# A change to a kernel

A Trainium2 kernel in raw Bass. Each change is traced through the code before it is run; then its result is given, and at the end why.

## The inputs

From the reference program:

~~~python
D_MODEL = 1024
BATCH = 1
SEQ = 256
DEPTH = 2
PLE_DIM = 256
SC_WIDTH = 512
SC_CONV = 3
GLA_HEADS = 4
GLA_DK = 64
GLA_DV = 128
GLA_GATE_RANK = 16
GLA_TAU = 16.0
GLA_CHUNK = 64
MLA_HEADS = 4
MLA_NOPE = 128
MLA_ROPE = 64
MLA_V = 128
MLA_Q_RANK = 256
MLA_KV_RANK = 128
ROPE_THETA = 10000.0
Q_BLOCK = 128
N_GROUPS = 8
EXPERTS_PER_GROUP = 8
N_EXPERTS = N_GROUPS * EXPERTS_PER_GROUP
TOP_K = 2
EXPERT_HIDDEN = 256
MOE_BLOCK = 128
DN_ALPHA = (2 * DEPTH) ** 0.25
DN_BETA = (8 * DEPTH) ** -0.25
LN_EPS = 1e-5
RMS_EPS = 1e-6
GLA_QK = GLA_HEADS * GLA_DK
GLA_VW = GLA_HEADS * GLA_DV
MLA_QK = MLA_NOPE + MLA_ROPE
MLA_VW = MLA_HEADS * MLA_V
IN_SPLIT_SIZES = (SC_WIDTH, SC_WIDTH, SC_WIDTH,
                  GLA_QK, GLA_QK, GLA_VW, GLA_GATE_RANK, GLA_VW,
                  MLA_Q_RANK, MLA_KV_RANK, MLA_ROPE,
                  D_MODEL, D_MODEL, D_MODEL)
BR_WIDTH = SC_WIDTH + GLA_VW + MLA_VW
kernel_name = "hybrid_conv_gla_mla_hmoe_deepnorm"
~~~

The reference program's inputs, by name, type and shape:

~~~text
x: float32 [1, 256, 1024]
p: float32 [2, 1, 256, 256]
positions: int32 [1, 256]
ln0_g: float32 [1024]
ln0_b: float32 [1024]
w_in: float32 [2, 1024, 6608]
w_conv: float32 [2, 3, 512]
w_gla_gate: float32 [2, 16, 256]
b_gla_gate: float32 [2, 256]
gla_norm_g: float32 [2, 128]
mla_q_norm_g: float32 [2, 256]
mla_kv_norm_g: float32 [2, 128]
w_uq: float32 [2, 256, 768]
w_ukv: float32 [2, 128, 1024]
w_br: float32 [2, 1536, 1024]
w_o: float32 [2, 1024, 1024]
ln1_g: float32 [2, 1024]
ln1_b: float32 [2, 1024]
w_grp: float32 [2, 1024, 8]
b_grp: float32 [2, 8]
w_exp: float32 [2, 1024, 8, 8]
b_exp: float32 [2, 8, 8]
w_gate: float32 [2, 64, 1024, 256]
w_up: float32 [2, 64, 1024, 256]
w_down: float32 [2, 64, 256, 1024]
ln2_g: float32 [2, 1024]
ln2_b: float32 [2, 1024]
w_ple_gate: float32 [2, 1024, 1024]
b_ple_gate: float32 [2, 1024]
w_ple_up: float32 [2, 256, 1024]
ln3_g: float32 [2, 1024]
ln3_b: float32 [2, 1024]
~~~

## The kernel

This version passes the check below. Parts that the changes do not touch are left out, as marked.

~~~python
from contextlib import ExitStack
import numpy as np
import concourse.bass as bass
from concourse import mybir
F32 = mybir.dt.float32
I32 = mybir.dt.int32
U32 = mybir.dt.uint32
ALU = mybir.AluOpType
ACT = mybir.ActivationFunctionType
AX = mybir.AxisListType
D, SEQ, DEPTH, PLE = 1024, 256, 2, 256
T, K = SEQ // 128, D // 128
# ... lines 13 to 16 left out
NG, EPG, NE, HID = 8, 8, 64, 256
# ... lines 18 to 20 left out
NLG = NG + NE
# ... lines 22 to 29 left out
RING = 12
SLOT = 2048
GROUPS = NE // 4
OVER = 16
ALLG = GROUPS + OVER // 4
# ... lines 35 to 52 left out
UNITS = ["lat0", "lat1", "gr0", "gr1", "gqk0", "gqk1", "gv0", "gv1", "uq", "ukv", "ab0", "ab1", "ac0", "ac1",
# ... lines 54 to 57 left out
MOE0 = len(UNITS)
MOE_UNITS = ALLG * 12
TAIL = ["p", "pup", "pgw00", "pgw01", "pgw10", "pgw11", "bple", "ln2", "ln3"]
TAIL0 = MOE0 + MOE_UNITS
PER_LAYER = TAIL0 + len(TAIL)
OVERG = OVER // 4
MID = GROUPS // 2
LAST_DOWN = range(MOE0 + 12 * (ALLG - 1) + 8, MOE0 + 12 * ALLG)
SIG, MERGED, EARLY, LATE, XSLOT = RING + 1, RING, RING + 2, RING + 8, RING + 9
SLOTS = RING + 10
def split_runs(slots):
    runs, n = [], 0
    for end in (4, 8, 10, 12):
        while n < end:
            m, step = n + 1, None
            while m < end and XSLOT not in (slots[m - 1], slots[m]) and (slots[m] < RING) == (slots[n] < RING):
                d = slots[m] - slots[m - 1]
# ... lines 75 to 77 left out
            runs.append((n, m))
            n = m
    return runs
def loaded_singly(s, n):
    return s == 0 or (s == 1 and n < 10) or MID <= s < MID + OVERG or (s == ALLG - 1 and n >= 8)
def plan():
    order, last, landings, over_landings, layers = list(range(RING)), {}, {}, {}, []
    last[order[-1]], landings[order[-1]] = 0, 1
    for L in range(DEPTH):
        r = [order[(MOE0 + i) % RING] for i in range(RING)]
# ... lines 88 to 90 left out
        runs = [split_runs(gate[i] + up[i] + down[i]) for i in range(2)]
        slots = [order[q % RING] for q in range(MOE0)]
        for s in range(ALLG):
            slots += gate[s % 2] + up[s % 2] + down[s % 2]
        slots += [r[0], r[1], r[2], r[3], r[4], r[5], r[7], r[8], r[9]]
        prev, land, over = [], [], []
        for i in range(RING, SLOTS):
            last[i] = None
        for q, slot in enumerate(slots):
            prev.append(last.get(slot))
            last[slot] = 1 + L * PER_LAYER + q
            table = over_landings if MOE0 + 12 * MID <= q < MOE0 + 12 * (MID + OVERG) else landings
            s, n = divmod(q - MOE0, 12)
            if 0 <= s < ALLG:
                n0, n1 = next(run for run in runs[s % 2] if run[0] <= n < run[1])
                leader = slots[q - n + n0]
                if n == n0 or loaded_singly(s, n):
# ... lines 108 to 110 left out
                if n == n1 - 1:
                    land[q - n + n0], over[q - n + n0] = land[q], over[q]
# ... lines 113 to 118 left out
        layers.append(dict(slots=slots, prev=prev, land=land, over=over, carried=carried, runs=runs))
    return layers
PLAN = plan()
SMALL_LOADS = 17
IDLE = {"first LayerNorm": 2, "first x": 1, "first xT": 0, "router": 0, "second LayerNorm": 6, "last hidden": 4, "last weights": 1, "last down": 1}
ROUND_LINKS, OVER_LINKS, TABLE_LINKS = 0, 0, 15
PAIRS = (MID - 2) // 2
def build(nc, a):
    ctx = ExitStack()
    with ctx:
        def sb(name, shape, dt=F32):
            return ctx.enter_context(nc.sbuf_tensor(name, shape, dt))
        def sem(name):
            return ctx.enter_context(nc.semaphore(name))
# ... lines 133 to 140 left out
        iota = sb("iota", [128, NE])
# ... lines 142 to 251 left out
        NR = 4 * (ALLG + 1)
        rankx = v2(area(T * NR), T, NR)
        wx = v2(area(T * NR), T, NR)
        by_group = v2(0, T, NE)
        nov = v2(area(NE), NE)
        cum = v2(area(NE), NE)
        ov = v2(area(4 * OVER), 4, OVER)
        cnt = v2(area(NE), NE)
# ... lines 260 to 278 left out
        ps = ctx.enter_context(nc.psum_tensor("ps", [128, 8, 512], F32))
        full = [sem(f"job_full{p}") for p in range(4)]
        free = [sem(f"job_free{p}") for p in range(4)]
        leaders = {layer["slots"][MOE0 + 12 * s + n0] for layer in PLAN for s in range(2) for n0, n1 in layer["runs"][s]}
        landed = {i: sem(f"landed{i}") for i in range(SLOTS) if i < RING or i in leaders}
        over_landed = {i: sem(f"over_landed{i}") for i in sorted(leaders)}
        ring_free = sem("ring_free")
# ... lines 286 to 299 left out
            "ya_ready max0_ready exp0_ready "
            "soft0_ready max1_ready exp1_ready soft1_ready o_squares "
            "xp0_ready xp_ready gexp_ready etop_ready over_ready table_ready "
            "alpha_ready acc_begun router_sums_ready "
            "first_rv silu_ready_rs cs_ready ang_ready").split()}
        dve_steps = sem("dve_steps")
        for n in DVE_STEPS:
            ev[n] = dve_steps
        ws_ready, xs_ready = sem("weight_sums"), sem("x_sums")
        rv_full, rv_read = sem("rv_products"), sem("rv_products_read")
        cx_full, cx_read = sem("cx_products"), sem("cx_products_read")
        product_full, product_read = sem("product_full"), sem("product_read")
        branch_full, branch_read = sem("branch_products"), sem("branch_products_read")
        branch_ws, ys_ready = sem("branch_weight_sums"), sem("y_sums")
        sig_ready = sem("sig_ready")
        gate_summed, merged_ready = sem("gate_summed"), sem("merged_ready")
        sig_used, pgs_sig = sem("sig_used"), sem("ple_sigmoid")
        P_ready, gathered, xg_a, xg_d = sem("P_ready"), sem("gathered"), sem("xg_by_act"), sem("xg_by_dve")
        pwt_full, pwt_ready = sem("pwt_full"), sem("pwt_ready")
        h_full, silu_ready, h_ready = sem("h_full"), sem("silu_ready"), sem("h_ready")
        ht_full, ht_ready = sem("ht_full"), sem("ht_ready")
        y_low, y_full, y_ready, y_high = sem("y_low_full"), sem("y_full"), sem("y_ready"), sem("y_high")
        combined, last_parts = sem("combined"), sem("last_down_third_quarter")
        last_quarter, low_combined = sem("last_down_quarter"), sem("low_combined")
        out_done = sem("out_done")
        last_half, out_half = sem("last_half"), sem("out_half")
        last_low = sem("last_product_low")
        passed = sem("waits_passed")
        power_in, power_out = sem("power_in"), sem("power_out")
        eps_added, mixed = sem("eps_added"), sem("mixed")
        second_logits, first_P = sem("second_logits"), sem("first_P")
        gathered_low = sem("gathered_low")
        first_half, first_evicted, last_gain = sem("first_x_low_normalised"), sem("first_xT_evicted"), sem("last_gain_in_psum")
        wo_low, gain_ready, x1T_low = sem("last_output_low"), sem("gain_in_psum"), sem("x1T_first_copied")
# ... lines 334 to 339 stand in the diff
            n = JOBS.index(name)
            return n % 4, len([j for j in JOBS[n % 4:n:4] if j != "none"])
        def pair(name):
            p = job(name)[0]
            return ps[:, 2 * p:2 * p + 2, :].rearrange("p a b -> p (a b)")
        def half(name, i):
            return ps[:, 2 * job(name)[0] + i, :]
        def place(h):
            return 2 * (h % 2) + h // 2
        def block_of(t, h):
            return 4 * (h % 2) + 2 * t + h // 2
        def wait_full(eng, name, L):
            p, i = job(name)
            eng.wait_ge(full[p], L * JOBS_OF[p] + (i + 1))
        def wait_free(eng, name, L):
            p, i = job(name)
            eng.wait_ge(free[p], L * JOBS_OF[p] + (i + 1))
        def wait_read(eng, name, L):
            p, i = job(name)
            eng.wait_ge(free[p], L * JOBS_OF[p] + (i + 2))
        def unit_pos(name):
            return UNITS.index(name) if name in UNITS else TAIL0 + TAIL.index(name)
        def slot_ap(i):
            if i < RING:
                return ring[:, i, :]
            if i == XSLOT:
                return x.rearrange("p t d -> p (t d)")
            o = slot0 + SLOT * (i - RING)
            return S[:, o:o + SLOT]
        def run_ap(slots):
            step = slots[1] - slots[0] if len(slots) > 1 else 1
            if slots[0] < RING:
                return ring[:, slots[0]:slots[-1] + 1:step, :]
            if slots[0] == XSLOT:
                return slot_ap(XSLOT).unsqueeze(1)
            o = RING
            return v2(slot0, 9, SLOT)[:, slots[0] - o:slots[-1] - o + 1:step, :]
        def run_of(L, s, n):
            return next(run for run in PLAN[L]["runs"][s % 2] if run[0] <= n < run[1])
        def leader_of(L, s, n):
            return PLAN[L]["slots"][MOE0 + 12 * s + run_of(L, s, n)[0]]
        def unit(name, L):
            return slot_ap(PLAN[L]["slots"][unit_pos(name)])
        def wait_unit(eng, name, L):
            q = unit_pos(name)
            eng.wait_ge(landed[PLAN[L]["slots"][q]], 16 * PLAN[L]["land"][q])
        def wait_ln3(eng, L):
            if L:
                wait_unit(eng, "ln3", L - 1)
            else:
                eng.wait_ge(landed[PLAN[0]["carried"]], 16)
# ... lines 391 to 395 left out
        def alone(eng):
            eng.sem_inc(passed, 1)
# ... lines 398 to 406 left out
        def power(L, what, t=0):
# ... lines 408 to 411 left out
        def _(sp):
            def issue(q, L, src, dst):
                wait_slot(q, L)
                sp.dma_start(dst, src).then_inc(landed[PLAN[L]["slots"][q]], 16)
            def wait_slot(q, L):
                slot, prev = PLAN[L]["slots"][q], PLAN[L]["prev"][q]
                if prev is not None:
                    sp.wait_ge(ring_free, prev + 1)
# ... lines 420 to 430 left out
                elif slot >= RING:
                    reader = unit_pos("wbr_b1" if slot == LATE else f"gate_{BRANCHES[-1]}01")
                    sp.wait_ge(ring_free, 1 + L * PER_LAYER + reader + 1)
            def w_rows(w, L, r0, nk, c0, nc_):
                return w[L:L + 1, r0:r0 + 128 * nk, c0:c0 + nc_].rearrange("l (k p) n -> p (l k) n", p=128)
            def rows_unit(q, L, w, r0, nk, c0, nc_):
                dst = slot_ap(PLAN[L]["slots"][q])[:, 0:nk * nc_].rearrange("p (k n) -> p k n", k=nk)
                issue(q, L, w_rows(w, L, r0, nk, c0, nc_), dst)
            def small_loads(L):
# ... lines 440 to 454 left out
                sp.dma_start(br[:, NG:NLG], a["b_exp"][L:L + 1, :].to_broadcast([128, NE])).then_inc(small, 16)
# ... lines 456 to 460 left out
            for L in range(DEPTH):
                for q, name in enumerate(UNITS):
                    if q == 4:
                        if L == 0:
                            sp.dma_start(slot_ap(PLAN[0]["carried"]), a["ln0"].rearrange("g d -> (g d)").unsqueeze(0)
                                         .to_broadcast([128, 2 * D])).then_inc(landed[PLAN[0]["carried"]], 16)
# ... lines 467 to 482 left out
                    elif name == "ln1":
                        issue(q, L, a["ln1"][L:L + 1, :, :].rearrange("l g d -> l (g d)")
                              .to_broadcast([128, 2 * D]), slot_ap(PLAN[L]["slots"][q]))
                def load(s, n, count, experts, arrived, step=None, skipped=0):
                    q, w = MOE0 + 12 * s + n, (a["w_gate"], a["w_up"], a["w_down"])[n // 4]
                    if loaded_singly(s, n) and PLAN[L]["prev"][q] is None:
                        wait_slot(q, L)
                    else:
                        last_reader = max(PLAN[L]["prev"][q:q + count]) + 1 - skipped
                        sp.wait_ge(ring_free, last_reader if step is None else step + last_reader)
                    alone(sp)
                    src = w[bass.ds(experts[n % 4], count), :, :]
                    src = src.rearrange("e (p k) n -> p e (k n)", k=K if n < 8 else 2)
                    sp.dma_start(run_ap(PLAN[L]["slots"][q:q + count]), src).then_inc(arrived[leader_of(L, s, n)], 16)
                def load_part(m, part, g=None, skipped=0):
                    s = m if m < MID else m + OVERG
                    if g is None:
                        experts = [L * NE + 4 * m + j for j in range(4)]
                    else:
                        experts = [g * 8 + (L * NE + 4 * m + j) for j in range(4)]
                    for n in part:
                        n0, n1 = run_of(L, s, n)
                        if loaded_singly(s, n):
                            load(s, n, 1, experts, landed, None, skipped)
                        elif n == n0:
                            load(s, n, n1 - n0, experts, landed, None if g is None else g * 24, skipped)
                def load_gate_by_halves(m):
                    experts = L * NE + 4 * m
                    for h in range(2):
                        for n0, n1 in [run for run in PLAN[L]["runs"][m % 2] if run[0] < 4]:
                            q = MOE0 + 12 * m + n0
                            if h == 0:
                                sp.wait_ge(half_gate, L + 1)
                            else:
                                sp.wait_ge(ring_free, max(PLAN[L]["prev"][q:q + n1 - n0]) + 1)
                            alone(sp)
                            src = a["w_gate"][experts + n0:experts + n1, :, :].rearrange("e (p k) n -> p e (k n)", k=K)
                            c = slice(1024 * h, 1024 * h + 1024)
                            sp.dma_start(run_ap(PLAN[L]["slots"][q:q + n1 - n0])[:, :, c], src[:, :, c]).then_inc(
                                early_gate if h == 0 else landed[leader_of(L, m, n0)], 16)
                GATE, UP, GATE_UP, DOWN_LO, DOWN_HI = range(4), range(4, 8), range(8), range(8, 10), range(10, 12)
                def load_pairs(m, first=0):
# ... lines 525 to 548 stand in the diff
                        for uu in range(2):
                            es = [sp.value_load(oe[0:1, bass.ds(g * 8 + (4 * uu + j), 1)], min_val=0, max_val=NE - 1)
                                  for j in range(4)]
                            for n in range(12):
                                load(MID + uu, n, 1, [e + L * NE for e in es], over_landed, g * 24)
# ... lines 554 to 568 stand in the diff
                            wait_slot(LAST_DOWN[n], L)
                        slot, e = PLAN[L]["slots"][LAST_DOWN[n]], L * NE + 4 * (GROUPS - 1) + n
                        src = a["w_down"][e:e + 1, :, :].rearrange("e (p c) n -> p c (e n)", c=2)
                        sp.dma_start(slot_ap(slot)[:, D * c + o:D * c + o + size], src[:, c, o:o + size]).then_inc(
                            landed[leader_of(L, ALLG - 1, 8 + n)] if c == 0 else (last_quarter if o else last_parts), 16)
                for i, name in enumerate(TAIL):
                    q = TAIL0 + i
                    if name in ("ln2", "ln3"):
                        issue(q, L, a[name][L:L + 1, :, :].rearrange("l g d -> l (g d)")
                              .to_broadcast([128, 2 * D]), slot_ap(PLAN[L]["slots"][q]))
                    elif name == "p":
                        rows_unit(q, L, a["p"], 0, T, 0, PLE)
                    elif name == "pup":
                        rows_unit(q, L, a["w_ple_up"], 0, 2, 0, D)
                    elif name.startswith("pgw"):
                        rows_unit(q, L, a["w_ple_gate"], 512 * int(name[4]), 4, 512 * int(name[3]), 512)
                    elif name == "bple":
                        issue(q, L, a["b_ple_gate"][L:L + 1, :].to_broadcast([128, D]),
                              slot_ap(PLAN[L]["slots"][q])[:, 0:D])
            for t in range(T):
                for n in range(2):
                    sp.wait_ge(out_half, 2 * t + n + 1)
                    sp.dma_start(a["out"][0, 128 * t:128 * t + 128, 512 * n:512 * n + 512],
                                 x[:, t, 512 * n:512 * n + 512]).then_inc(out_done, 16)
            sp.wait_ge(out_done, 16 * 2 * T)
        @block.gpsimd
        def _(pool):
            for sm in (*free, x_ready):
                pool.sem_inc(sm, 1)
            n = 1
            def c(ins):
                nonlocal n
                n += 1
                ins.then_inc(pool_chain, 1)
# ... lines 603 to 632 left out
            pool.iota(iota[:, :], [[1, NE]], base=0, channel_multiplier=0, allow_small_or_imprecise_dtypes=True)
# ... lines 634 to 650 left out
        def _(pe):
# ... lines 652 to 696 left out
            def flush(ins):
                if pending[0]:
                    ins.then_inc(ring_free, pending[0])
                    pending[0] = 0
            def product(out, lhsT, rhs, more=False, signal=None):
# ... lines 702 to 707 left out
                if signal is not None:
# ... lines 709 to 735 left out
            def tm_quarter(name, unit_names, lhsT, L, t, n, between=None):
                start_job(name, L)
                for k in range(K):
# ... lines 739 to 746 left out
                    if between is not None and k in between:
# ... lines 748 to 750 left out
            keep_clock(ps[:, 7, :].rearrange("p (a n) -> p a n", a=4), IDLE["first LayerNorm"])
            pe.wait_ge(pre_vec, 16)
            pe.transpose(ps[:, 6, 0:16], ln0rows, ident[0:16, 0:16]).then_inc(ln0_full, 1)
            keep_clock(ps[:, 7, :].rearrange("p (a n) -> p a n", a=4), IDLE["first x"])
            transposes_of_x("xT", 0, 0, 0)
            pe.wait_ge(lnT_ready, 1)
            keep_clock(ps[:, 7, :].rearrange("p (a n) -> p a n", a=4), IDLE["first xT"])
            for L in range(DEPTH):
# ... lines 759 to 824 left out
                first = True
                for h in range(MH):
                    for k in range(2):
                        ins = mm(pair("qn")[:, h * SEQ:h * SEQ + SEQ], wuq[:, k, h, 0:NOPE], cqT[:, k, :],
                                 start=(k == 0), stop=(k == 1))
                        if first:
                            flush(ins)
                            first = False
# ... lines 833 to 1117 left out
                def rank_of_first_tile():
                    start_job("rank0", L)
                    once(pe, "asg0_ready", L)
                    end_job("rank0", mm(half("rank0", 0)[:, 0:NE], tri[:, :], asg[:, 0, :], start=True, stop=True))
# ... lines 1122 to 1189 left out
                pe.sem_inc(ring_free, pending[0])
                pending[0] = 0
                r, counts = half("rank", 0)[:, 0:NE], half("rank", 1)[:, 256:256 + NE]
# ... lines 1193 to 1196 left out
                end_job("rank", mm(counts, ones[:, :], asg[:, 1, :], start=False, stop=True, skip_group_check=True))
                begin_acc(1, 1).then_inc(ev["acc_begun"], 1)
                def slot_of(s, n, arrived, count, step):
                    q = MOE0 + 12 * s + n
                    n0, n1 = run_of(L, s, n)
                    if n == n0:
                        turn = 16 * PLAN[L][count][q]
                        each = 16 * (n1 - n0 if count == "over" else 1) * (1 if n < 10 else 2)
                        pe.wait_ge(arrived[leader_of(L, s, n)], turn if isinstance(step, int) else step * each + turn)
                    return slot_ap(PLAN[L]["slots"][q])
                def gather(c, pb):
                    pe.wait_ge(P_ready, c)
                    for k in range(K):
                        for t in range(T):
                            ins = mm(ps[:, k // 4, (k % 4) * 128:(k % 4) * 128 + 128], xT[:, k, 128 * t:128 * t + 128],
                                     Psel[pb][:, t, :], start=(t == 0), stop=(t == T - 1))
                        if k == 3:
                            ins.then_inc(gathered_low, 1)
                    ins.then_inc(gathered, 1)
                def gather_taken(c):
                    pe.wait_ge(xg_a, c)
                    pe.wait_ge(xg_d, c)
                def gate_up(s, arrived, count, step=0, first=False, between=None, taken=None):
                    for i in range(2):
                        w = [slot_of(s, 4 * i + j, arrived, count, step).rearrange("p (k n) -> p k n", k=K)
                             for j in range(4)]
                        for k in range(K):
                            if taken is not None and i == 0 and k % 4 == 0:
                                pe.wait_ge(xg_a if k == 0 else xg_d, taken)
                            for j in range(4):
                                ins = mm(ps[32 * j:32 * j + 32, 2, i * 256:i * 256 + 256],
                                         xgT[:, k, 32 * j:32 * j + 32], w[j][:, k, :],
                                         start=(k == 0), stop=(k == K - 1))
                                if (s, i, k, j) == (0, 0, 3, 3):
# ... lines 1231 to 1236 stand in the diff
                            ins.then_inc(ring_free, 4)
                            if between is not None:
                                between()
                    ins.then_inc(h_full, 1)
                def hidden_transposes(c):
                    pe.wait_ge(h_ready, c)
                    for cc in range(2):
                        ins = pe.transpose(ps[:, 3, 128 * cc:128 * cc + 128], hperm[:, cc, :], ident[:, :])
                        if cc == 0:
                            ins.then_inc(ring_free, 1)
                    ins.then_inc(ht_full, 1)
                def weight_transposes(c, pb):
                    pe.wait_ge(ht_ready, c)
                    pe.wait_ge(weights_ready, c)
                    for t in range(T):
                        ins = pe.transpose(ps[:, 3, 256 + 128 * t:384 + 128 * t], Pw[pb][:, t, :], ident[:, :])
                    ins.then_inc(pwt_full, 1)
                def down(s, arrived, count, step=0, parted=False):
                    if parted:
                        slots = [PLAN[L]["slots"][q] for q in LAST_DOWN]
                        w = [slot_ap(slot).rearrange("p (c n) -> p c n", c=2) for slot in slots]
                        order = [(n, cc) for cc in range(2) for n in range(2)]
                    else:
                        w = [slot_of(s, 8 + j, arrived, count, step).rearrange("p (c n) -> p c n", c=2) for j in range(4)]
                        order = [(n, cc) for n in range(2) for cc in range(2)]
                    for n, cc in order:
                        if parted and (n, cc) == (0, 0):
                            for n0, q in zip(range(8, 12), LAST_DOWN):
                                if n0 == run_of(L, s, n0)[0]:
                                    pe.wait_ge(landed[leader_of(L, s, n0)], 16 * PLAN[L]["land"][q])
                        elif parted and cc == 1:
                            pe.wait_ge((last_parts, last_quarter)[n], 64 * (L + 1))
                        for j in range(4):
                            ins = mm(ps[32 * j:32 * j + 32, n, :], hT[:, cc, 32 * j:32 * j + 32],
                                     w[j][:, cc, n * 512:n * 512 + 512], start=(cc == 0), stop=(cc == 1),
                                     skip_group_check=parted)
                            if n == 1 and cc == 1 and j == 2:
                                ins.then_inc(ring_free, 3)
# ... lines 1275 to 1279 left out
                def combine(c, alone_behind=False):
                    pe.wait_ge(y_ready, c)
                    pe.wait_ge(pwt_ready, c)
                    for t in range(T):
                        for n in range(2):
# ... lines 1285 to 1287 left out
                            if alone_behind and t == 0 and n == 0:
                                ins.then_inc(ring_free, 1)
                    ins.then_inc(combined, 1)
                def last_combine(c):
                    pe.wait_ge(y_ready, c)
                    pe.wait_ge(pwt_ready, c)
                    combination(0, 0).then_inc(ring_free, 1)
# ... lines 1295 to 1308 left out
                def section(s0, ends):
                    c0 = L * ALLG + s0
                    first = s0 == 0
                    def turn(uu, c, step, last=False):
                        gather(c + 2, (uu + 1) % 2)
                        hidden_transposes(c + 1)
                        gather_taken(c + 2)
                        if uu == 1:
                            pe.wait_ge(early_gate, 16 * sum(run[0] < 4 for layer in PLAN[:L + 1] for run in layer["runs"][0]))
                        weight_transposes(c + 1, uu % 2)
                        down(s0 + uu, landed, "land", step)
                        if last:
                            def between():
                                combine(c + 1)
                            gate_up(s0 + uu + 1, landed, "land", step, between=between)
                        else:
                            gate_up(s0 + uu + 1, landed, "land", step)
                            combine(c + 1)
                    if first:
# ... lines 1328 to 1331 left out
                    gate_up(s0, landed, "land", first=True, taken=c0 + 1)
                    with pe.Fori(0, PAIRS) as g:
                        for uu in range(2):
                            turn(uu, g * 2 + (c0 + uu), g)
                    turn(MID - 2, c0 + MID - 2, 0, ends)
# ... lines 1337 to 1342 left out
                    down(s0 + MID - 1, landed, "land", parted=ends)
# ... lines 1344 to 1349 left out
                alone(pe)
                n_over = pe.value_load(oe[0:1, OVER:OVER + 1], min_val=0, max_val=OVER)
                with pe.If(n_over > 0):
                    with pe.Fori(0, OVERG // 2) as g:
                        for uu in range(2):
                            c = g * 2 + (L * ALLG + MID + uu + 1)
                            gather(c, 0)
                            gather_taken(c)
                            gate_up(MID + uu, over_landed, "over", g, first=True)
                            hidden_transposes(c)
                            weight_transposes(c, 0)
                            down(MID + uu, over_landed, "over", g)
                            combine(c, True)
                with pe.Else():
                    pe.drain()
                    for sm in (gathered_low, gathered, pwt_full, h_full, ht_full, y_low, y_full, combined):
                        pe.sem_inc(sm, OVERG)
                section(MID + OVERG, True)
# ... lines 1368 to 1409 left out
        def _(act):
# ... lines 1411 to 1414 left out
            def copy_out(name, L, dst, src):
                wait_full(act, name, L)
                done(name, act.copy(dst, src))
# ... lines 1418 to 1444 left out
            for L in range(DEPTH):
# ... lines 1446 to 1532 left out
                act.wait_ge(xfinal, xT_turn(L, 1, 0))
                permuted(0, 0, 128).then_inc(ev["xp0_ready"], 1)
                wait_unit(act, "ln1", L)
                wait_read(act, "logit0", L)
                act.copy(pair("logit0"), unit("ln1", L)[:, 0:D]).then_inc(gain_ready, 1)
                mixed_copy(1, 0)
                act.wait_ge(x1T_low, 2 * L + 1)
                act.copy(x1T_of[1][:, 4:6, :], half("x1T1_hi", 0)[:, 0:256].rearrange("p (k n) -> p k n", k=2)).then_inc(x1T_low, 1)
                copy_out("x1T1_hi", L, x1T_of[1][:, 6:8, :], half("x1T1_hi", 1)[:, 256:512].rearrange("p (k n) -> p k n", k=2))
                act.wait_ge(second_logits, L + 1)
                once(act, "x1_half", L)
                permuted(1, 0, 64)
                act.wait_ge(xfinal, xT_turn(L, 1, 1))
                permuted(1, 64, 128).then_inc(ev["xp_ready"], 1)
                once(act, "gmax_ready", L)
                link(act.mul(rt[:, :, 16:17], rt[:, :, 0:1], -1.0))
                for t in range(T):
                    ins = act.activation(rt[:, t, 40:48], lg[:, t, 0:NG], ACT.Exp, bias=rt[:, t, 16:17],
                                         accum_out=rt[:, t, 17:18])
                ins.then_inc(ev["gexp_ready"], 1)
                once(act, "dtop_ready", L)
                link(act.mul(rt[:, :, 18:19], rt[:, :, 8:9], -1.0))
                for t in range(T):
                    ins = act.activation(rt[:, t, 19:20], rt[:, t, 9:10], ACT.Exp, bias=rt[:, t, 18:19])
                ins.then_inc(ev["etop_ready"], 1)
                def take_gather(c):
                    act.wait_ge(gathered_low, c)
                    act.copy(xgT[:, 0:4, :].rearrange("p k n -> p (k n)"), ps[:, 0, :]).then_inc(xg_a, 1)
                def take_silu(c):
                    act.wait_ge(h_full, c)
                    act.activation(silu, ps[:, 2, 0:256], ACT.Silu).then_inc(silu_ready, 1)
                def take_hidden(c):
                    act.wait_ge(ht_full, c)
                    act.copy(hT.rearrange("p c n -> p (c n)"), ps[:, 3, 0:256]).then_inc(ht_ready, 1)
# ... lines 1567 to 1580 stand in the diff
                section(0)
                once(act, "over_ready", L)
                alone(act)
                n_over = act.value_load(oe[0:1, OVER:OVER + 1], min_val=0, max_val=OVER)
                with act.If(n_over > 0):
                    with act.Fori(0, OVERG) as g:
                        c = g + (L * ALLG + MID + 1)
                        take_gather(c)
                        take_silu(c)
                        take_hidden(c)
                        take_down(c)
                with act.Else():
                    act.drain()
                    for sm in (xg_a, silu_ready, ht_ready, y_ready):
                        act.sem_inc(sm, OVERG)
                section(MID + OVERG)
                copy_out("pTr", L, pT.rearrange("p a n -> p (a n)"), pair("pTr")[:, 0:512])
                copy_out("pu0", L, pus[:, 0, :, :].rearrange("p t n -> p (t n)"), pair("pu0"))
                xT_low("x2T", L, 0, vecT[:, 33:49])
                copy_out("pu1", L, pus[:, 1, :, :].rearrange("p t n -> p (t n)"), pair("pu1"))
                xT_low("x2T", L, 1, vecT[:, 33:49])
                for t in range(T):
                    for n in range(2):
                        if (t, n) == (1, 1) and L + 1 < DEPTH:
                            xT_low("xT", L + 1, 0, lnT)
                        if (t, n) == (1, 1) and L + 1 == DEPTH:
                            act.wait_ge(last_half, 1)
                            act.activation(pgs[:, 1, 1, 0:256], pgs[:, 1, 1, 0:256], ACT.Sigmoid).then_inc(pgs_sig, 1)
                            wait_read(act, "pg11", L)
                            act.activation(pgs[:, 1, 1, 256:512], pgs[:, 1, 1, 256:512], ACT.Sigmoid).then_inc(pgs_sig, 1)
                            continue
                        wait_read(act, f"pg{t}{n}", L)
                        act.activation(pgs[:, n, t, :], pgs[:, n, t, :], ACT.Sigmoid).then_inc(pgs_sig, 1)
                        if (t, n) == (0, 1) and L + 1 == DEPTH:
# ... lines 1615 to 1617 left out
        def _(dve):
# ... lines 1619 to 1626 left out
            def ln_stats(src, t, h):
                link(dve.bn_stats(st6[:, t, h, :], src[:, t, 512 * h:512 * h + 512]))
            def moments(t):
                dve.bn_aggr(mv[:, t, :], st6[:, t, :, :]).then_inc(power_in, 1)
            def normalise_x(src, L, what, t):
                dve.wait_ge(power_out, power(L, what, t))
                dve.tensor_scalar(x[:, t, :], src[:, t, :], mv[:, t, 0:1], rstd[:, t:t + 1],
# ... lines 1634 to 1643 left out
            def rows_ln3(L):
                return rows_of("ln3", L - 1) if L else rows(PLAN[0]["carried"])
# ... lines 1646 to 1689 left out
            for L in range(DEPTH):
# ... lines 1691 to 1841 left out
                alone(dve)
# ... lines 1843 to 1846 left out
                def mask_and_max(t, name, sct, n):
                    wait_full(dve, name, L)
                    p2 = 2 * job(name)[0]
                    src = ps[:, p2:p2 + 2, 0:2 * n].rearrange("p b (h n) -> p b h n", h=2)
                    dst = sct.rearrange("p (b h) n -> p b h n", b=2)
                    if t == 1:
                        dve.tensor_copy(dst[:, :, :, 0:128], src[:, :, :, 0:128])
                    ins = dve.tensor_tensor(dst[:, :, :, n - 128:n], src[:, :, :, n - 128:n],
# ... lines 1855 to 1894 left out
                def x_sums(first):
                    if first:
# ... lines 1897 to 1902 left out
                    dve.wait_ge(xs_ready, 2 * L + (1 if first else 2))
# ... lines 1904 to 1963 left out
                def read(n, i, ins):
# ... lines 1965 to 2001 left out
                def branch_out(n, b):
# ... lines 2003 to 2010 left out
                    def merge(t, h, value, of=None):
                        out, sg = merged[:, t, 512 * h:512 * h + 512], sig[:, t, h, :]
                        ins = dve.tensor_tensor(out if n == 0 else sg, sg, value, ALU.mult)
                        if of is None:
# ... lines 2015 to 2067 left out
                for n, b in enumerate(BRANCHES):
# ... lines 2069 to 2072 left out
                    read(n, 1, dve.tensor_copy(u2, pa))
# ... lines 2074 to 2084 left out
                    read(n, 2, dve.tensor_tensor(g11, u2, pc, ALU.add))
# ... lines 2086 to 2090 left out
                    read(n, 3, dve.tensor_tensor(g11, g11, pd, ALU.add))
# ... lines 2092 to 2155 left out
                def select(t):
# ... lines 2157 to 2166 left out
                    alone(dve)
# ... lines 2168 to 2176 left out
                    alone(dve)
                    signalled("dtop_ready", t, dve.max(rt[:, t, 8:16], o))
                    alone(dve)
# ... lines 2180 to 2185 left out
                def rank(t):
# ... lines 2187 to 2190 left out
                    ins = dve.scalar_tensor_tensor(rankx[:, t, 0:NE], half(("rank0", "rank")[t], 0)[:, 0:NE], 1.0,
# ... lines 2192 to 2197 left out
                    link(dve.tensor_scalar(rankx[:, t, 0:NE], rankx[:, t, 0:NE], 1.0, None, ALU.subtract))
# ... lines 2199 to 2223 left out
                done("rank", dve.tensor_copy(cnt, half("rank", 1)[:, 256:256 + NE]))
                dve.memset(rankx[:, :, NE + OVER:NR], -1.0)
                dve.memset(wx[:, :, NE + OVER:NR], 0.0)
                wait_read(dve, "rank", L)
                dve.wait_ge(P_ready, L * ALLG + 1)
# ... lines 2229 to 2244 left out
                for t in range(T):
                    dve.tensor_scalar(wx[:, t, 0:NE], iota[:, :], rt[:, t, 25:26], rt[:, t, 23:24], ALU.is_equal, ALU.mult)
# ... lines 2247 to 2249 left out
                link(dve.tensor_tensor(wx[:, :, 0:NE], wx[:, :, 0:NE], PwT[:, 0:128].rearrange("p (t e) -> p t e", t=2), ALU.add))
                weigh_P(slice(0, 4), 0)
                def table():
                    i16 = iota[:, 0:OVER].unsqueeze(2).to_broadcast([128, OVER, NE])
                    def over_e(ap):
                        return ap.unsqueeze(1).to_broadcast([128, OVER, NE])
                    link(dve.tensor_tensor_scan(cum, ones[:, 0:NE], nov, 0.0, ALU.mult, ALU.add))
# ... lines 2257 to 2262 left out
                    signal("table_ready", dve.tensor_scalar(oe[:, 0:OVER], ov[:, 0, :], float(NE - 1), None, ALU.min))
                    link(dve.tensor_tensor(big[0], over_e(iota[:, :]),
                                           ov[:, 0, :].unsqueeze(2).to_broadcast([128, OVER, NE]), ALU.is_equal))
                    for t in range(T):
                        link(dve.tensor_tensor(big[1], big[0], over_e(rankx[:, t, 0:NE]), ALU.mult))
                        link(dve.tensor_reduce(rankx[:, t, NE:NE + OVER], big[1], AX.X, ALU.add))
                        dve.tensor_tensor(rankx[:, t, NE:NE + OVER], rankx[:, t, NE:NE + OVER], ov[:, 2, :],
                                          ALU.subtract)
                        link(dve.tensor_tensor(big[1], big[0], over_e(wx[:, t, 0:NE]), ALU.mult))
                        link(dve.tensor_reduce(wx[:, t, NE:NE + OVER], big[1], AX.X, ALU.add))
                def take_gather(c):
                    dve.wait_ge(gathered, c)
                    dve.tensor_copy(xgT[:, 4:8, :].rearrange("p k n -> p (k n)"), ps[:, 1, :]).then_inc(xg_d, 1)
                def take_hidden(c):
                    dve.wait_ge(silu_ready, c)
                    dve.tensor_tensor(hperm.rearrange("p c q -> p q c"), silu.rearrange("p (q c) -> p q c", c=2),
                                      ps[:, 2, 256:512].rearrange("p (q c) -> p q c", c=2), ALU.mult).then_inc(h_ready, 1)
# ... lines 2280 to 2282 left out
                def take_down(c):
                    dve.wait_ge(y_full, c)
                    dve.tensor_copy(ysb[:, 512:1024], ps[:, 1, :]).then_inc(y_high, 1)
# ... lines 2286 to 2291 left out
                def section(s0, m0):
                    c0 = L * ALLG + s0
                    take_gather(c0 + 1)
                    build_P(slice(4 * m0 + 4, 4 * m0 + 8), 1, c0 + 2)
                    weigh_P(slice(4 * m0 + 4, 4 * m0 + 8), 1)
                    if m0 == 0:
                        count_overfull()
                    begun = ch.base + ch.c
                    alone(dve)
                    with dve.Fori(0, PAIRS) as g:
                        ch.base, ch.c = g * ROUND_LINKS + begun, 0
                        for uu in range(ROUND):
                            c = g * ROUND + (c0 + uu + 1)
                            take_hidden(c)
                            take_gather(c + 1)
                            take_PwT(c)
                            take_down(c)
                            build_P(bass.ds(g * (4 * ROUND) + 4 * (m0 + uu + 2), 4), uu, c + 2)
                            weigh_P(bass.ds(g * (4 * ROUND) + 4 * (m0 + uu + 2), 4), uu)
                        assert ch.c == ROUND_LINKS
                    ch.base, ch.c = begun + PAIRS * ROUND_LINKS, 0
                    take_hidden(c0 + MID - 1)
                    take_gather(c0 + MID)
                    take_PwT(c0 + MID - 1)
                    take_down(c0 + MID - 1)
                    take_hidden(c0 + MID)
                    take_PwT(c0 + MID)
                    take_down(c0 + MID)
# ... lines 2320 to 2322 left out
                with dve.If(n_over > 0):
                    ch.base, ch.c = start, 0
                    dve.wait_ge(combined, L * (ALLG - 1) + MID)
                    table()
                    alone(dve)
                    assert ch.c == TABLE_LINKS
                    with dve.Fori(0, OVERG) as g:
                        ch.base, ch.c = g * OVER_LINKS + (start + TABLE_LINKS), 0
                        c = g + (L * ALLG + MID + 1)
                        build_P(bass.ds(g * 4 + NE, 4), 0, c)
                        weigh_P(bass.ds(g * 4 + NE, 4), 0)
                        take_gather(c)
                        take_hidden(c)
                        take_PwT(c)
                        take_down(c)
                        assert ch.c == OVER_LINKS
                with dve.Else():
                    dve.drain()
                    for sm, n in ((P_ready, 1), (weights_ready, 1), (xg_d, 1), (pwt_ready, 1), (y_high, 1), (h_ready, 1)):
                        dve.sem_inc(sm, n * OVERG)
                    dve.sem_inc(dve_chain, TABLE_LINKS)
                    dve.sem_inc(ev["table_ready"], 1)
                ch.base, ch.c = start + TABLE_LINKS + OVERG * OVER_LINKS, 0
                build_P(slice(4 * MID, 4 * MID + 4), 0, L * ALLG + MID + OVERG + 1)
                weigh_P(slice(4 * MID, 4 * MID + 4), 0)
                section(MID + OVERG, MID)
# ... lines 2349 to 2430 left out
def kernel(**inputs):
# ... lines 2432 to 2434 left out
    lay = {
# ... lines 2436 to 2438 left out
        "w_exp": arr["w_exp"].reshape(DEPTH, D, NE), "b_exp": arr["b_exp"].reshape(DEPTH, NE),
        "w_gate": arr["w_gate"].reshape(DEPTH * NE, D, HID), "w_up": arr["w_up"].reshape(DEPTH * NE, D, HID),
        "w_down": arr["w_down"].reshape(DEPTH * NE, HID, D),
# ... lines 2442 to 2454 left out
~~~

## The check

Each version is built for the chip and then run in the instruction-level simulator with its race detector on. The run must end, and the outputs must be finite and agree with the reference within bounds. A version can fail by a data race, a semaphore race, a deadlock, NaN or inf, wrong values, a read of memory that it has not written, or a refusal by the build. The simulator fills memory that was never written with NaN and refuses most reads of bytes that still belong to an earlier tile.

## Change 1, to the kernel above

~~~diff
--- before.py
+++ after.py
@@ -334,6 +334,7 @@
         second_rank = sem("second_rank")
         half_gate, early_gate = sem("half_first_gate_read"), sem("third_gate_low_landed")
         weights_ready = sem("weights_ready")
+        down_read = sem("down_matrices_read")
         def bank(p, i=0):
             return 2 * (p % 4) + i
         def job(name):
@@ -525,24 +526,17 @@
                     with sp.Fori(first, PAIRS) as g:
                         for uu in range(2):
                             load_part(m + uu, GATE_UP, g)
-                            load_part(m + uu - 1, DOWN_HI, g)
-                            load_part(m + uu, DOWN_LO, g)
                 load_part(0, range(12))
                 load_part(1, GATE_UP)
                 load_part(1, DOWN_LO)
                 load_gate_by_halves(2)
                 load_part(2, UP)
-                load_part(1, DOWN_HI)
-                load_part(2, DOWN_LO)
                 load_part(3, GATE_UP)
-                load_part(2, DOWN_HI)
-                load_part(3, DOWN_LO)
                 load_pairs(2, 1)
                 once(sp, "over_ready", L)
                 alone(sp)
                 n_over = sp.value_load(oe[0:1, OVER:OVER + 1], min_val=0, max_val=OVER)
                 with sp.If(n_over > 0):
-                    load_part(MID - 1, DOWN_HI)
                     once(sp, "table_ready", L)
                     alone(sp)
                     with sp.Fori(0, OVERG // 2) as g:
@@ -554,15 +548,16 @@
                     load_part(MID, GATE_UP)
                 with sp.Else():
                     load_part(MID, GATE_UP, None, 12 * OVERG)
-                    load_part(MID - 1, DOWN_HI)
                     sp.sem_inc(ring_free, 12 * OVERG)
                     for q in range(MOE0 + 12 * MID, MOE0 + 12 * (MID + OVERG)):
                         sp.sem_inc(over_landed[leader_of(L, *divmod(q - MOE0, 12))], 16)
                 load_part(MID, DOWN_LO)
-                load_pairs(MID + 1)
-                load_part(GROUPS - 1, GATE)
-                load_part(GROUPS - 2, DOWN_HI)
-                load_part(GROUPS - 1, UP)
+                load_part(MID + 1, GATE_UP)
+                load_part(MID, DOWN_HI)
+                load_part(MID + 1, DOWN_LO)
+                load_part(MID + 2, GATE_UP)
+                load_pairs(MID + 1, 1)
+                load_part(GROUPS - 1, GATE_UP)
                 for c, o, size in ((0, 0, D), (1, 0, 512), (1, 512, 512)):
                     for n in range(4):
                         if c == 0:
@@ -1231,6 +1226,8 @@
                                     ins.then_inc(half_gate, 1)
                                 if i == 0 and k == 0 and j == 0 and not first:
                                     ins.then_inc(ring_free, 1)
+                                if i == 0 and k == 0 and j == 1 and not first:
+                                    ins.then_inc(down_read, 1)
                                 if i == 1 and k == K - 1 and j == 2:
                                     ins.then_inc(ring_free, 3)
                         if i == 0:
@@ -1567,14 +1564,35 @@
                 def take_down(c):
                     act.wait_ge(y_low, c)
                     act.copy(ysb[:, 0:512], ps[:, 0, :]).then_inc(y_ready, 1)
+                def load_down(m, n, turn, g=None):
+                    act.wait_ge(down_read, turn)
+                    alone(act)
+                    s = m if m < MID else m + OVERG
+                    for n0, n1 in [run for run in PLAN[L]["runs"][s % 2] if n <= run[0] < n + 2]:
+                        q, e = MOE0 + 12 * s + n0, L * NE + 4 * m + n0 - 8
+                        src = a["w_down"][bass.ds(e if g is None else g * 8 + e, n1 - n0), :, :]
+                        act.dma_start(run_ap(PLAN[L]["slots"][q:q + n1 - n0]), src.rearrange("e (p k) n -> p e (k n)", k=2)).then_inc(
+                            landed[leader_of(L, s, n0)], 16)
                 def section(s0):
-                    c0 = L * ALLG + s0
+                    c0, m0, pairs = L * ALLG + s0, s0 if s0 < MID else s0 - OVERG, PAIRS if s0 < MID else PAIRS - 1
+                    turns = 2 * (MID - 1) * L + (MID - 1 if s0 else 0)
                     take_gather(c0 + 1)
-                    with act.Fori(0, MID - 1) as g:
-                        take_silu(g + (c0 + 1))
-                        take_gather(g + (c0 + 2))
-                        take_hidden(g + (c0 + 1))
-                        take_down(g + (c0 + 1))
+                    def turn(c):
+                        take_silu(c)
+                        take_gather(c + 1)
+                        take_hidden(c)
+                        take_down(c)
+                    with act.Fori(0, pairs) as g:
+                        for uu in range(2):
+                            turn(g * 2 + (c0 + uu + 1))
+                            load_down(m0 + uu + 1, 10, g * 2 + (turns + uu + 1), g)
+                            load_down(m0 + uu + 2, 8, g * 2 + (turns + uu + 1), g)
+                    for i in range(2 * pairs, MID - 1):
+                        turn(c0 + i + 1)
+                        if m0 + i + 1 < (MID, GROUPS - 1)[s0 > 0]:
+                            load_down(m0 + i + 1, 10, turns + i + 1)
+                        if m0 + i + 2 < (MID, GROUPS - 1)[s0 > 0]:
+                            load_down(m0 + i + 2, 8, turns + i + 1)
                     take_silu(c0 + MID)
                     take_hidden(c0 + MID)
                     take_down(c0 + MID)
~~~

### Trace

1. The hunks in order.
   - A semaphore `down_read` is added.
   - `load_pairs` on SP keeps only `GATE_UP`.
   - The SP prologue loses DOWN_HI of 1 and 2 and DOWN_LO of 2 and 3. `load_part(MID - 1, DOWN_HI)` leaves both arms of the SP `If`.
   - The SP tail loads GATE_UP 9, DOWN_HI 8, DOWN_LO 9 and GATE_UP 10 by name, then `load_pairs(MID + 1, 1)`, then GATE_UP 15.
   - PE `gate_up` increments `down_read` at (i, k, j) = (0, 0, 1) when not `first`.
   - ACT gains `load_down`, with DMAs into down slots that increment `landed`, and `section` is unrolled by pairs.

2. Constants: GROUPS 16, OVERG 4, ALLG 20, MID 8, PAIRS 3, and 22 slots. The new prologue loads 12 units of group 0, then GATE_UP 1 and DOWN_LO 1, before anything waits for a freed slot: 12 + 8 + 2 = 22. In `slot_of`, `each` doubles for n >= 10. So DOWN_HI uses one slot pair for both parities, while gate, up and DOWN_LO have two sets each. The exact slot lists are left out, but both facts agree.

3. Is each down matrix loaded exactly once? First section on ACT: m0 = 0, pairs = 3.
   - g=0, uu=0: HI 1, LO 2. g=0, uu=1: HI 2, LO 3.
   - g=1: HI 3, LO 4, HI 4, LO 5.
   - g=2: HI 5, LO 6, HI 6, LO 7.
   - i=6: `m0 + i + 1` = 7 < 8 gives HI 7, while 8 < 8 fails.
   SP covers all of 0 and LO 1. Groups 0 to 7 are complete with no duplicate.

4. Second section: s0 = 12, m0 = 8, pairs = 2.
   - g=0: HI 9, LO 10, HI 10, LO 11. g=1: HI 11, LO 12, HI 12, LO 13.
   - i=4: HI 13, LO 14. i=5: 14 < 15 gives HI 14, no LO 15. i=6: nothing.
   SP covers LO 8, HI 8, LO 9 and, by the split loads, group 15. `load_pairs(9, 1)` gives GATE_UP 11, 12, 13, 14 for g = 1, 2, and 15 is named. Complete.

5. Are the addresses right? `e = L * NE + 4 * m + n0 - 8` gives 4m for n0 = 8 and 4m + 2 for n0 = 10, the old `experts[n % 4]`; `g * 8` advances two groups. The largest dynamic m is 13 at L = 1: start 64 + 52 + 2 = 118 plus 2 stays within 128. The filter `n <= run[0] < n + 2` takes every run in its half, as `split_runs` cuts at 8, 10 and 12. None of these s is `loaded_singly` for the n loaded (s=1 is single only for n < 10; 13 to 18 never), so one DMA with 16 per run matches the unchanged `land` counts. g moves s by an even number, so slots and leader hold. A DRAM to SBUF copy from ACT is HWDGE and does not cast.

6. Do the `down_read` counts match? Each section makes one `first=True` call and seven others: six in `Fori(0, PAIRS)` and one in `turn(MID - 2, ...)`. Over groups pass `first=True` and add none. So there are 7 per section, 14 per layer. ACT uses `turns = 14 * L`, plus 7 when s0 is 12. First wait 1, middle (g=1, uu=1) 4, last of section one 7. Section two starts at 8 and ends at 13; increment 14 has no waiter, and layer 1 starts at 15 = 14 + 1. Exact, with PE the only producer.

7. Does the count protect the slots? Increment i + 1 comes in `gate_up(s0 + i + 1)`, issued after `down(s0 + i)`. The Trainium skill's TensorE page states that MATMULs complete in program order, so all reads by `down(s0 + i)` are finished. ACT then overwrites the HI pair (last held by group i) and LO of group i + 2 (last held by group i). HI 1 waits for down 0; LO 10 waits for down 8. Both WARs close. The j=1 instruction carries no other increment: j=0 has the single `ring_free`, and the others sit at j=2 or j=3.

8. `landed` is now fed from two queues. Can a wait be met by the wrong DMA? SP HI 0 lands, PE waits for it, reads, signals `down_read`, and only then does ACT issue HI 1. Going back, HI 7 from ACT is waited for by PE before down 7; SP's over loads or HI 8 wait for `ring_free` past that read. LO behaves likewise: LO 7 to SP's LO 9, LO 6 to LO 8. HI 14 to the last split load goes through `wait_slot(LAST_DOWN[n], L)`. The two-DMAs-in-flight hazard of the DMA page needs both outstanding on one semaphore; this chain never allows that between one group's load and the next.

9. Does SP lose a wait something else used? Each gate or up load still waits for its own previous reader: group 4 at g=1 waits 24 plus the reader of group 2's base, which is group 2. In `Else`, the wait for down 6 before `sp.sem_inc(ring_free, 12 * OVERG)` is gone. Could the earlier +48 release a load early? LO 8 has s = 12 and a previous reader at s = 10; less 48 that is group 6, the real last user. HI 8 maps from s = 11 to group 7. The value is a PE prefix plus SP's own ordered 48, and all printed `ring_free` waits are on SP. The earlier timing changes no threshold.

10. Is there a cycle? ACT's new wait follows `take_down(c)`, so `y_ready` has already been given. PE reaches `gate_up(s + 1)` after `down(s)`, and that needs gate weights from SP, whose waits involve only PE reads. The gather taken before it, c + 2 on PE, is served by `take_gather(c + 1)` inside the same ACT turn, before `take_down`. With `between=combine`, the j=1 increment comes before `between`. PE's next stop on ACT's DMA is `down(s + 1)`, whose HI data was issued at that increment. For group 7, HI 7 waits for 7 and `gate_up(7)` gives it. Group 15 needs nothing from ACT.

11. Do SP's reordered tail loads block? GATE_UP 8 goes first, then in the non-over case LO 8, GATE_UP 9 (reader group 7), HI 8 (down 7), LO 9, GATE_UP 10. PE needs gate 8 and 9, then HI 8 for down 8; HI 8 waits only for down 7. This matches the old order of 9 GATE_UP, 8 HI, 9 LO. The line reporting group 7's last down read is among the omitted ones, but that need is unchanged.

12. ACT's turns: c runs over c0 + 1 to c0 + 7, each with `take_gather(c + 1)`, then silu, hidden and down for c0 + 8. The old Fori of 7 had the same values. `silu`, `hT` and `ysb` are not down slots in any printed line. The new semaphore adds one to a total that cannot be formed from the printed lines; that stays a small build risk.

13. No fault is found. The riskiest new access is the ACT DMA into the shared HI pair while PE runs. It is closed by `act.wait_ge(down_read, turn)` against the increment in the next `gate_up`, with in-order matmul completion. Remaining risk is the omitted slot tables and the semaphore total. The forecast is that the version will pass.

Verdict before the run: it passes the check (chance of passing: 84 in 100).

### Result

The version passed the check. It also gave the right result on a Trainium2 chip.

## Why change 1 passed

A near version failed with a semaphore race:

~~~text
SemaphoreRace: Activation (I-6431) waits for semaphore $140 ring_free >= 124, which can be met by SP (I-639) (incremented it to 168) and also by PE (I-2985) (incremented it to 171), PE (I-2989) (incremented it to 172): on hardware the wait may pass after either.
~~~

From that version to this one:

~~~diff
--- before.py
+++ after.py
@@ -335,4 +335,5 @@
         half_gate, early_gate = sem("half_first_gate_read"), sem("third_gate_low_landed")
         weights_ready = sem("weights_ready")
+        down_read = sem("down_matrices_read")
         def bank(p, i=0):
             return 2 * (p % 4) + i
@@ -1226,4 +1227,6 @@
                                 if i == 0 and k == 0 and j == 0 and not first:
                                     ins.then_inc(ring_free, 1)
+                                if i == 0 and k == 0 and j == 1 and not first:
+                                    ins.then_inc(down_read, 1)
                                 if i == 1 and k == K - 1 and j == 2:
                                     ins.then_inc(ring_free, 3)
@@ -1562,11 +1565,10 @@
                     act.wait_ge(y_low, c)
                     act.copy(ysb[:, 0:512], ps[:, 0, :]).then_inc(y_ready, 1)
-                def load_down(m, n, g=None):
+                def load_down(m, n, turn, g=None):
+                    act.wait_ge(down_read, turn)
+                    alone(act)
                     s = m if m < MID else m + OVERG
                     for n0, n1 in [run for run in PLAN[L]["runs"][s % 2] if n <= run[0] < n + 2]:
                         q, e = MOE0 + 12 * s + n0, L * NE + 4 * m + n0 - 8
-                        read = max(PLAN[L]["prev"][q:q + n1 - n0]) + 1
-                        act.wait_ge(ring_free, read if g is None else g * 24 + read)
-                        alone(act)
                         src = a["w_down"][bass.ds(e if g is None else g * 8 + e, n1 - n0), :, :]
                         act.dma_start(run_ap(PLAN[L]["slots"][q:q + n1 - n0]), src.rearrange("e (p k) n -> p e (k n)", k=2)).then_inc(
@@ -1574,4 +1576,5 @@
                 def section(s0):
                     c0, m0, pairs = L * ALLG + s0, s0 if s0 < MID else s0 - OVERG, PAIRS if s0 < MID else PAIRS - 1
+                    turns = 2 * (MID - 1) * L + (MID - 1 if s0 else 0)
                     take_gather(c0 + 1)
                     def turn(c):
@@ -1583,12 +1586,12 @@
                         for uu in range(2):
                             turn(g * 2 + (c0 + uu + 1))
-                            load_down(m0 + uu + 1, 10, g)
-                            load_down(m0 + uu + 2, 8, g)
+                            load_down(m0 + uu + 1, 10, g * 2 + (turns + uu + 1), g)
+                            load_down(m0 + uu + 2, 8, g * 2 + (turns + uu + 1), g)
                     for i in range(2 * pairs, MID - 1):
                         turn(c0 + i + 1)
                         if m0 + i + 1 < (MID, GROUPS - 1)[s0 > 0]:
-                            load_down(m0 + i + 1, 10)
+                            load_down(m0 + i + 1, 10, turns + i + 1)
                         if m0 + i + 2 < (MID, GROUPS - 1)[s0 > 0]:
-                            load_down(m0 + i + 2, 8)
+                            load_down(m0 + i + 2, 8, turns + i + 1)
                     take_silu(c0 + MID)
                     take_hidden(c0 + MID)
~~~

Moving the down loads to ACT could most easily have broken in what ACT waits for before it overwrites a down slot. In the near version `load_down` used `act.wait_ge(ring_free, ...)`. PE raises `ring_free`, but in the no-overflow arm SP also executes `sp.sem_inc(ring_free, 12 * OVERG)`, a step of 48. SP issues that behind GATE_UP of `MID`, with nothing that orders it after ACT's wait or after the PE increments which that wait counts.

The message shows both sources: ACT's wait for 124 can be met by SP's increment to 168, and by PE's to 171 and 172. The message states the rule: the wait may pass after either. If SP's 48 meets it, ACT's DMA could replace matrices that PE still reads. The message names no group; a `load_down` in the first section is likely.

Here `down_read` is raised only in PE's `gate_up`, at `i == 0 and k == 0 and j == 1 and not first`. Each section adds 7, which matches `turns`. The increment comes after the previous `down`, and the TensorE page says that MATMULs complete in program order, so those reads are finished. SP can keep its jump: every printed `ring_free` wait is on SP, in program order with it.

The trace in hindsight. The forecast was right. Steps 6, 7 and 9 decided it: one producer, 7 increments per section, in-order completion, and `ring_free` waits on SP alone.

Step 2, "before anything waits for a freed slot", is false: each `load` calls `wait_slot` or waits on `ring_free`. Step 5, "largest dynamic m is 13 ... 64+52+2 = 118": dynamic group 13 is DOWN_LO, start 116; HI 13 is unrolled, and the largest start is HI 14's 122, still within 128. Step 10, SP "waits involve only PE reads": SP also waits for `over_ready` and `table_ready`. Step 11, "gate 8 and 9, then HI 8": `turn` runs `down` of 8 before `gate_up` of 9.

The result settles the doubts over omitted slot tables and the semaphore total.

To carry over. When slot loads move to another engine, check every producer of the semaphore that guards them: a bulk increment ordered with the old waiter by its own queue need not be ordered after the new one's wait, or after the increments which that wait counts.
